# A change to a kernel

A Trainium2 kernel in raw Bass for eight cores. Each change is traced through the code before it is run; then its result is given, and at the end why.

## The inputs

From the reference program:

~~~python
D_MODEL = 2048
BATCH = 1
SEQ = 512
DEPTH = 1
MIX_WIDTH = D_MODEL
GLA_HEADS = 4
GLA_DV = MIX_WIDTH // 2 // GLA_HEADS
GLA_DK = GLA_DV // 2
GLA_RANK = 16
GLA_TAU = 16.0
GLA_CHUNK = 64
ATT_HEADS = 16
ATT_HD = (MIX_WIDTH - GLA_HEADS * GLA_DV) // ATT_HEADS
DILATED_PATTERNS = ((128, 1), (512, 4), (2048, 16))
PEER_NKEYS = 128
PEER_EXPERTS = PEER_NKEYS * PEER_NKEYS
PEER_HEADS = 8
PEER_TOPK = 16
PEER_DQ = 256
PEER_TOKEN_BLOCK = 64
EPS = 1e-6
NEG = -1e30
GLA_QK = GLA_HEADS * GLA_DK
GLA_V = GLA_HEADS * GLA_DV
ATT_W = ATT_HEADS * ATT_HD
IN_SPLITS = (GLA_QK, GLA_QK, GLA_V, GLA_V, GLA_RANK, GLA_RANK, ATT_W, ATT_W, ATT_W)
IN_WIDTH = sum(IN_SPLITS)
kernel_name = "hymba_gla_dilated_peer_encoder"
_drawn_inputs = setup_inputs
def setup_inputs(seed: int = 0) -> dict:
    key = jax.random.key(seed)
    ks = jax.random.split(key, 20)
    nrm = lambda k, shape, scale: jax.random.normal(k, shape, jnp.float32) * scale
    L = DEPTH
    return {
        "x": nrm(ks[0], (BATCH, SEQ, D_MODEL), 1.0),
        "norm1_g": 1.0 + nrm(ks[1], (L, D_MODEL), 0.02),
        "w_in": nrm(ks[2], (L, D_MODEL, IN_WIDTH), D_MODEL ** -0.5),
        "gla_gate_up_f": nrm(ks[3], (L, GLA_RANK, GLA_QK), GLA_RANK ** -0.5),
        "gla_gate_bias_f": nrm(ks[4], (L, GLA_QK), 0.1),
        "gla_gate_up_b": nrm(ks[5], (L, GLA_RANK, GLA_QK), GLA_RANK ** -0.5),
        "gla_gate_bias_b": nrm(ks[6], (L, GLA_QK), 0.1),
        "gla_norm_g": 1.0 + nrm(ks[7], (L, GLA_DV), 0.02),
        "att_norm_g": 1.0 + nrm(ks[8], (L, ATT_W), 0.02),
        "w_out": nrm(ks[9], (L, MIX_WIDTH, D_MODEL), MIX_WIDTH ** -0.5),
        "norm2_g": 1.0 + nrm(ks[10], (L, D_MODEL), 0.02),
        "peer_w_q": nrm(ks[11], (L, D_MODEL, PEER_HEADS * PEER_DQ), D_MODEL ** -0.5),
        "peer_sub_keys": nrm(ks[12], (L, PEER_HEADS, 2, PEER_NKEYS, PEER_DQ // 2), (PEER_DQ // 2) ** -0.5),
        "peer_u": nrm(ks[13], (L, PEER_EXPERTS, D_MODEL), D_MODEL ** -0.5),
        "peer_v": nrm(ks[14], (L, PEER_EXPERTS, D_MODEL), 0.5),
        "final_norm_g": 1.0 + nrm(ks[15], (D_MODEL,), 0.02),
    }
def setup_inputs(seed=0):
    import zlib
    import numpy as np
    out = dict(_drawn_inputs(seed))
    spreads = {}
    factors = {}
    for name, (base, spread) in spreads.items():
        noise = np.random.default_rng([zlib.crc32(name.encode()), seed]).standard_normal(out[name].shape)
        drawn = base * np.exp(spread * noise) if base else spread * noise
        out[name] = __import__('jax').numpy.asarray(drawn.astype(out[name].dtype))
    for name, factor in factors.items():
        out[name] = (out[name] * factor).astype(out[name].dtype)
    return out
~~~

## The kernel

This version passes the check below. Parts that the changes do not touch are left out, as marked.

~~~python
from contextlib import ExitStack
import concourse.bass as bass
import numpy as np
from concourse import mybir
F32 = mybir.dt.float32
F32R = mybir.dt.float32r
U32 = mybir.dt.uint32
ALU = mybir.AluOpType
ACT = mybir.ActivationFunctionType
AX = mybir.AxisListType
CORES = 8
P = 128
# ... lines 13 to 17 left out
D = 2048
KD = D // P
HEADS, DK, DV, RANK = 4, 128, 256, 16
DVT = DV // P
ATT_HEADS, HD = 16, 64
PAIRS = ATT_HEADS // 2
NKEYS, PEER_HEADS, TOPK = 128, 8, 16
# ... lines 25 to 29 left out
BLOCK = 512
QUARTER = 4
XT = KD // QUARTER
LAST = QUARTER - 1
# ... lines 34 to 38 left out
def places(name):
    return tuple(m for m, n in enumerate(ORDER) if n == name)
M_AV, M_GV = (places("av0"), places("av1")), (places("gv0"), places("gv1"))
M_GATE, M_GK, M_AK, M_AB, M_XT = places("gate")[0], places("gk"), places("ak"), places("ab"), places("xt")
M_GQ, M_GR0, M_GR1, M_AQ0, M_AQ1 = OWN_JOBS = (places("gq"), places("gr0"), places("gr1"), places("aq0"), places("aq1"))
OWN_BANKS = (4, 5, 4, 5, 4)
HEAD_BANKS = (3, 0, 1, 2)
M_OG, M_OA, M_Q = places("og"), places("oa"), places("q")[0]
H_END = M_OA[-1]
SPLIT = sorted([M_GATE, *M_GK, *M_AK, *M_AB, *M_XT, *M_AV[0], *M_AV[1]])
# ... lines 49 to 54 stand in the diff
TURN_Q = (M_Q + LAST,) + tuple(min(M_Q + 4 * b + 4, NTILES - 1) for b in range(1, HEAD_BLOCKS))
KEY_Q = (M_Q + LAST,) + tuple(min(M_Q + 4 * b + 5, NTILES - 1) for b in range(1, HEAD_BLOCKS))
WARM_UP = 26
EARLY_DOTS = 4
EIGHT = TOPK // 2
ROUNDS = HEAD_BLOCKS * TOPK
H_BANKS, ATT_BANKS = (0, 1), (2, 3)
N2_BANKS = (6, 7, 0, 1)
GATHERS = [("u", r) for r in range(TOPK)]
for _r in range(ROUNDS - TOPK):
    GATHERS += [("v", _r), ("u", _r + TOPK)]
GATHERS += [("v", _r) for _r in range(ROUNDS - TOPK, ROUNDS)]
C_IDN, C_FOLD = 0, P
C_N1 = 2 * P
C_N2, C_ATT, C_GLA = C_N1 + KD, C_N1 + 2 * KD, C_N1 + 2 * KD + PAIRS
C_SLOPE = C_GLA + DVT
C_EARLIER, C_LATER = C_SLOPE + PAIRS, C_SLOPE + PAIRS + TT
# ... lines 72 to 81 left out
HALF_VALUES = AT * BLOCK
VALUES = HALF_VALUES + 2 * TT * HEADS * OWN
def bank_of(m):
    if m >= M_Q:
        return 2 + (m - M_Q) // 4 % 2
    for job, bank in zip(OWN_JOBS, OWN_BANKS):
        if m in job:
            return bank
    for job, bank in zip(M_GV, (5, 4)):
        if m in job:
            return bank
    if m in M_GK:
        return HEAD_BANKS[M_GK.index(m)]
    if m in M_AK:
        return (3, 2, 4, 4)[M_AK.index(m)]
    return 4
def turn_of(m):
    return LOADS.index(("w", m))
def turn_of_features(i):
    return LOADS.index(("x", i))
FIRST_HALF = KD + D // 2
# ... lines 103 to 138 left out
class Chain:
    def __init__(self, eng, sem):
        self.eng, self.sem, self.n = eng, sem, 0
    def __call__(self, ins):
        self.after(self.mark(ins))
    def mark(self, ins):
        self.n += 1
        ins.then_inc(self.sem, 1)
        return self.n
    def after(self, n):
        self.eng.wait_ge(self.sem, n)
def layer(nc, x_first, x_t, x_tok, x_own, weights, gate_w, peer_u, peer_v, sub_keys, table, gate_up, gate_mask, gate_add, scan_mask, dist, count,
          gain_f, out):
    with ExitStack() as ctx:
        def sb(name, shape, dt=F32):
            return ctx.enter_context(nc.sbuf_tensor(name, shape, dt))
        def sem(name):
            return ctx.enter_context(nc.semaphore(name))
        psum = ctx.enter_context(nc.psum_tensor("psum", [P, 8, T], F32))
        ring = sb("ring", [P, RING, D])
# ... lines 159 to 161 left out
        with nc.sbuf_tensor("w_parts", [P, MORE, D], F32R) as w_parts:
            pass
        ring_more = sb("ring_more", [P, MORE, D])
# ... lines 165 to 173 left out
        y_gla, y_att, y_gained = sb("y_gla", [P, PAIRS, OWN]), own_x[:, 0:PAIRS], own_x[:, PAIRS:KD]
# ... lines 175 to 203 left out
        x_first_t = work[:, 3072:3072 + KD + D]
# ... lines 205 to 221 left out
        x_out, gain_f_t, gain_row = work[:, 0:1024], work[:, 1024:2048], work[0:1, 3072:5120]
# ... lines 223 to 237 left out
        experts = tk(8)[:, 0:ROUNDS].bitcast(U32)
        gates, dots, weight, gelu = [tk(8)[:, 64 * n:64 * n + 64] for n in (1, 2, 3)] + [tk(9)[:, 0:64]]
        top_exp = tk(9)[:, 64:64 + ROUNDS]
        count_up = const[:, C_COUNT:C_COUNT + TOPK]
        small = tk(9)[:, 192:208]
        ss, r2, tk_neg, tk_sum, tk_inv = small[:, 0:2], small[:, 4:5], small[:, 5:6], small[:, 6:7], small[:, 7:8]
        ss_f, r_f, unused_root = small[:, 8:10], small[:, 12:13], small[:, 13:14]
        s_raw = [sem(f"s_raw{n}") for n in range(SLOTS)]
        s_gather = [sem(f"s_gather{n}") for n in range(FIRST_ONCE)]
        s_first_x, s_first_w = [[sem(f"{name}{i}") for i in range(2)] for name in ("s_first_x", "s_first_w")]
        s_first_hi, s_first_lo = sem("s_first_hi"), sem("s_first_lo")
        s_w_hi, s_w_lo, s_tile_done = sem("s_w_hi"), sem("s_w_lo"), sem("s_tile_done")
        s_table, s_gate_tables, s_att_tables, s_late_tables = [sem(n) for n in (
            "s_table", "s_gate_tables", "s_att_tables", "s_late_tables")]
        s_ones, s_act_hi, s_act_lo, s_own_x = sem("s_ones"), sem("s_act_hi"), sem("s_act_lo"), sem("s_own_x")
        s_x_square, s_x_added, s_r_sums, s_inverse, s_rms, s_r_twice = [sem(n) for n in (
            "s_x_square", "s_x_added", "s_r_sums", "s_inverse", "s_rms", "s_r_twice")]
        s_vector_step, s_scalar_step, s_pool_step = sem("s_vector_step"), sem("s_scalar_step"), sem("s_pool_step")
        s_rows_taken, s_turned, s_gq, s_gr, s_silu, s_aq_zero, s_aq = [sem(n) for n in (
            "s_rows_taken", "s_turned", "s_gq", "s_gr", "s_silu", "s_aq_zero", "s_aq")]
        s_gate_taken, s_ext, s_z, s_gate_log, s_la, s_cum, s_decay = [sem(n) for n in (
            "s_gate_taken", "s_ext", "s_z", "s_gate_log", "s_la", "s_cum", "s_decay")]
        s_v_rows, s_decayed, s_scores, s_at_copied, s_at_masked = [sem(n) for n in (
            "s_v_rows", "s_decayed", "s_scores", "s_at_copied", "s_at_masked")]
        s_weighed, s_mix, s_mix_hi, s_mix_lo, s_half_mixed, s_mixed = [sem(n) for n in (
            "s_weighed", "s_mix", "s_mix_hi", "s_mix_lo", "s_half_mixed", "s_mixed")]
        s_head_square, s_head_inverse, s_head_rms, s_gla_y = [sem(n) for n in (
            "s_head_square", "s_head_inverse", "s_head_rms", "s_gla_y")]
        s_ak_taken, s_logits, s_biased, s_max, s_probs, s_probs_turned, s_counted, s_prob_sum = [sem(n) for n in (
            "s_ak_taken", "s_logits", "s_biased", "s_max", "s_probs", "s_probs_turned", "s_counted", "s_prob_sum")]
        s_values, s_y_gained, s_y_att = sem("s_values"), sem("s_y_gained"), sem("s_y_att")
        s_att_square, s_att_sum, s_att_inverse, s_att_rms, s_att_out = [sem(n) for n in (
            "s_att_square", "s_att_sum", "s_att_inverse", "s_att_rms", "s_att_out")]
        s_residual, s_h_part, s_h_rows, s_h_turned, s_h_summed, s_h_gain, s_h_square, s_square_folded, s_n2_turned = [sem(n) for n in (
            "s_residual", "s_h_part", "s_h_rows", "s_h_turned", "s_h_summed", "s_h_gain", "s_h_square", "s_square_folded", "s_n2_turned")]
        s_n2_inverse, s_n2_rms, s_n2, s_q_rows, s_q_turned, s_q_t, s_key_scores, s_key_taken = [sem(n) for n in (
            "s_n2_inverse", "s_n2_rms", "s_n2", "s_q_rows", "s_q_turned", "s_q_t", "s_key_scores", "s_key_taken")]
# ... lines 275 to 282 stand in the diff
        def gathered(eng, g):
            n = FIRST_GATHER + g
            eng.wait_ge(s_gather[place_of(n)], 16 * uses(n))
        def buffer(n):
            p = place_of(n)
            if p >= FIRST_PART:
                part = (*PARTS, *ONCE_PARTS)[p - FIRST_PART]
                return late[:, D * part:D * (part + 1)]
            return ring[:, p] if p < RING else ring_more[:, FREED[p - RING]]
        def features(i):
            return x_first_t[:, KD:KD + D] if i == 0 else buffer(turn_of_features(i))
        def gains_of(k):
            return x_first_t[:, k:k + 1]
        def place_free(eng, n):
# ... lines 297 to 300 left out
            elif last < FIRST_GATHER:
# ... lines 302 to 307 left out
                elif m in SPLIT:
                    eng.wait_ge(s_w_lo, SPLIT.index(m))
                else:
                    eng.wait_ge(s_tile_done, m + 1)
            else:
                what, r = GATHERS[last - FIRST_GATHER]
                eng.wait_ge(s_dot if what == "u" else s_v_round, r + 1)
        @block.sync
        def _(sp):
            for i in range(2):
                c, w = slice(FIRST_HALF * i, FIRST_HALF + D // 2 * i), slice(D // 2 * i, D // 2 * (i + 1))
                sp.dma_start(x_first_t[:, c], x_first[:, c]).then_inc(s_first_x[i], 16)
                sp.dma_start(buffer(0)[:, w], weights[0, :, w]).then_inc(s_first_w[i], 16)
            for n in range(1, FIRST_GATHER):
                place_free(sp, n)
                what, m = LOADS[n]
                if what == "x":
                    src = x_t[m - 1]
                elif m in M_XT:
                    src = x_tok[M_XT.index(m)]
                else:
                    src = gate_w if m == M_GATE else weights[m - sum(t < m for t in (M_GATE, *M_XT))]
# ... lines 330 to 338 stand in the diff
            link = Chain(pool, s_pool_step)
            pool.wait_ge(s_act_lo, QUARTER)
            pool.wait_ge(s_x_square, 2)
            pool.dma_start(up, gate_up).then_inc(s_gate_tables, 16)
            pool.dma_start(gmask, gate_mask).then_inc(s_gate_tables, 16)
            pool.dma_start(gadd, gate_add).then_inc(s_gate_tables, 16)
            pool.dma_start(scan_t, scan_mask).then_inc(s_gate_tables, 16)
# ... lines 346 to 348 left out
                pool.wait_ge(s_at_copied, 2 * (h + 1))
                for b in range(2):
                    for d in range(2):
                        nc.gpsimd.affine_select(out=at[:, b, d], in_=at[:, b, d], compare_op=ALU.is_ge, fill=0.0, base=-1 if b > d else 0,
                                                pattern=[[1 - 2 * d, OWN]], channel_multiplier=2 * d - 1).then_inc(s_at_masked, 1)
            pool.wait_ge(s_mix_lo, HEADS)
            pool.dma_start(dist_t, dist).then_inc(s_att_tables, 16)
# ... lines 356 to 368 stand in the diff
            for g, (what, r) in enumerate(GATHERS):
                n = FIRST_GATHER + g
                pool.wait_ge(s_experts, r // EIGHT + 1)
                place_free(pool, n)
                pool.indirect_dma_start(buffer(n), None, peer_u if what == "u" else peer_v,
                                        bass.IndirectOffsetOnAxis(experts[:, r:r + 1], 0)).then_inc(s_gather[place_of(n)], 16)
        @block.scalar
        def _(eng):
            link = Chain(eng, s_scalar_step)
            def split(m):
                n, w = turn_of(m), SPLIT.index(m)
# ... lines 380 to 383 left out
            def root(dst, inverted, count_of, done):
                eng.wait_ge(inverted, count_of)
                nc.scalar.activation(dst, dst, ACT.Sqrt).then_inc(done, 1)
# ... lines 387 to 394 left out
            def value_rows(b):
                eng.wait_ge(s_rms, 1)
                eng.wait_ge(s_tile_done, M_AV[b][-1] + 1)
                for s in range(AT):
                    nc.scalar.activation(vbuf[:, HALF_VALUES * b + BLOCK * s:HALF_VALUES * b + BLOCK * (s + 1)], psum[:, s], ACT.Copy, scale=r_tok[:, s:s + 1]).then_inc(s_v_rows, 1)
            def gate_logs(h):
# ... lines 401 to 405 left out
                link(nc.scalar.activation(la, la, ACT.Exp, scale=-1.0))
                nc.scalar.activation(la, la, ACT.Ln, bias=1.0).then_inc(s_gate_log, 1)
            def gate_exps(h):
# ... lines 409 to 413 left out
                for d in range(2):
                    block = in_time(decay[:, n, T * d:T * d + P])
                    link.mark(nc.scalar.activation(grow[:, d], block, ACT.Exp, bias=mid[:, n, 0, d:d + 1], scale=-1.0 / TAU))
                    last = link.mark(nc.scalar.activation(q_local[:, d], in_time(decay[:, n, T * d:T * d + P])[:, 0], ACT.Exp, bias=mid[:, n, 1, d:d + 1], scale=1.0 / TAU))
                link.after(last)
                nc.scalar.activation(decay[:, n], decay[:, n], ACT.Exp, scale=1.0 / TAU).then_inc(s_decay, 1)
            def copy_at(h):
# ... lines 421 to 425 left out
                for b in range(2):
                    nc.scalar.activation(at[:, b], psum[0:OWN, HEAD_BANKS[h], HALF * b:HALF * b + P].rearrange("p (d q) -> p d q", q=OWN),
                                         ACT.Copy, scale=r_twice[0:OWN, 2 * b:2 * b + 1]).then_inc(s_at_copied, 1)
# ... lines 429 to 436 left out
            def head_rows(b):
                root(g_r[:, b:b + 1], s_head_inverse, b + 1, s_head_rms)
                eng.wait_ge(s_head_rms, b + 1)
                nc.scalar.activation(rows[:, 0:256], psum[:, bank_of(M_GV[b][0]), 0:DV], ACT.Copy, scale=g_r[:, b:b + 1]).then_inc(s_rows_taken, 1)
# ... lines 441 to 443 left out
            def top_exps(b):
                eng.wait_ge(s_top, b + 1)
                nc.scalar.activation(top_exp[:, TOPK * b:TOPK * (b + 1)], top, ACT.Exp, bias=tk_neg, scale=r2, accum_out=tk_sum).then_inc(s_top_exp, 1)
            def squares(i):
                if i:
                    eng.wait_ge(s_x_added, i)
                nc.scalar.activation(sq, features(i), ACT.Square).then_inc(s_x_square, 1)
            def features_hi(k):
                nc.scalar.activation(act_hi[:, k], features(k // QUARTER)[:, BLOCK * (k % QUARTER):BLOCK * (k % QUARTER + 1)],
                                     ACT.Copy, scale=gains_of(k)).then_inc(s_act_hi, 1)
            eng.wait_ge(s_ones, 1)
            nc.scalar.activation(a_r, ones[:, 0:1], ACT.Copy)
            for n in range(2):
                eng.wait_ge(s_first_x[n], 16)
                for i in (2 * n, 2 * n + 1):
                    features_hi(i)
                eng.wait_ge(s_first_w[n], 16)
                for i in (2 * n, 2 * n + 1):
# ... lines 462 to 474 stand in the diff
            value_rows(0)
            gate_logs(0)
            split(M_GK[1])
            gate_exps(0)
            gate_logs(1)
            take_rows(0)
            split(M_GK[2])
# ... lines 482 to 511 left out
            split(M_AK[0])
            value_rows(1)
            split(M_AK[1])
# ... lines 515 to 517 left out
            split(M_AK[2])
            exps(1)
            split(M_AK[3])
# ... lines 521 to 523 left out
            for i in range(1, QUARTER):
                split(M_AB[i])
            for a in range(ALONE, PAIRS):
                exps(a)
            root(a_r, s_att_inverse, 1, s_att_rms)
            for i in range(2):
                eng.wait_ge(s_h_rows, i + 1)
                if i:
# ... lines 532 to 539 stand in the diff
                        eng.wait_ge(s_q_turned, b) if b else eng.wait_ge(s_turned, len(OWN_JOBS) + 2)
                        nc.scalar.copy(rows[:, :], psum[:, bank_of(M_Q + 4 * b)]).then_inc(s_q_rows, 1)
                        if 1 <= b < 3:
                            top_exps(b - 1)
                    if m == TURN_Q[b]:
                        eng.wait_ge(s_q_turned, b + 1)
                        if b:
# ... lines 547 to 552 stand in the diff
                            nc.scalar.activation(n2[:, BLOCK * j:BLOCK * (j + 1)], psum[:, N2_BANKS[j]], ACT.Copy, scale=r2).then_inc(s_n2, 1)
            for b in range(HEAD_BLOCKS):
                if b < 2:
                    top_exps(2 + b)
                c = slice(TOPK * b, TOPK * (b + 1))
                eng.wait_ge(s_dot, TOPK * (b + 1))
                nc.scalar.activation(gelu[:, c], dots[:, c], ACT.Gelu).then_inc(s_gelu, 1)
            for i in range(2):
                eng.wait_ge(s_gain_spread, i + 1)
                nc.scalar.copy(gain_f_t[:, BLOCK * i:BLOCK * (i + 1)], psum[:, 2 + i]).then_inc(s_gain_rows, 1)
            eng.wait_ge(s_n2_rms, 1)
            nc.scalar.activation(unused_root, r2, ACT.Sqrt)
            for i in range(2):
                eng.wait_ge(s_v_round, ROUNDS + i)
                if i:
# ... lines 568 to 573 stand in the diff
                return [w[:, SPLIT.index(m) % 2].rearrange("p (k c) -> p k c", c=columns) for w in (w_hi, w_lo)]
            def column_tile(m):
                hi, lo = parts(m, P)
                o = psum[:, bank_of(m)]
                if m == M_GATE:
                    for k in range(KD):
                        between(m, k)
                        nc.tensor.matmul(o, hi[:, k], act_hi[:, k], start=(k == 0), stop=False)
# ... lines 582 to 592 left out
            def four_columns_tile(m, q):
                hi, lo = parts(m, BLOCK)
                for i in range(QUARTER):
                    between(m, i)
                    k = QUARTER * q + i
                    for j in (3, 0, 1, 2):
                        o, c = psum[:, AB_BANKS[j], 0:SEEN], slice(P * j, P * (j + 1))
                        if k == 0:
                            pe.wait_ge((s_biased, s_counted, s_y_att, s_ak_taken)[j], ALONE)
# ... lines 602 to 605 left out
            def row_tile(m, q):
                hi, lo = parts(m, BLOCK)
# ... lines 608 to 620 left out
            def mixed_tile(m):
                hi, lo = parts(m, BLOCK)
                j = M_XT.index(m)
                for f in range(QUARTER):
# ... lines 625 to 627 left out
                    o, c = psum[:, 6 + f // 2, 256 * (f % 2):256 * (f % 2 + 1)], slice(P * f, P * (f + 1))
# ... lines 629 to 635 left out
            def own_tile(m, first, last_part, features, bank, tokens):
                landed(pe, turn_of(m))
                tile_in = buffer(turn_of(m)).rearrange("p (k c) -> p k c", c=BLOCK)
# ... lines 639 to 643 left out
            def head_values(m, b, q):
                landed(pe, turn_of(m))
                tile_in = buffer(turn_of(m)).rearrange("p (k c) -> p k c", c=BLOCK)
                for i in range(QUARTER):
                    for e in range(2):
                        c = 256 * i + OWN * (2 * b + e)
                        last = nc.tensor.matmul(psum[OWN * e:OWN * (e + 1), bank_of(m), 0:DV], mixed(q)[:, c:c + OWN],
                                                tile_in[:, i, DV * e:DV * (e + 1)], start=(q == 0 and i == 0), stop=(q == LAST and i == LAST))
                last.then_inc(s_tile_done, 1)
            def out_tile(m, y, banks, first, closed):
                landed(pe, turn_of(m))
                tile_in = buffer(turn_of(m))
                for i in range(2):
                    for e in range(2):
                        c = 2 * e + i
                        last = nc.tensor.matmul(psum[OWN * e:OWN * (e + 1), banks[i]], y, tile_in[:, BLOCK * c:BLOCK * (c + 1)],
# ... lines 660 to 667 left out
            def before(m):
# ... lines 669 to 676 left out
                elif m == M_GR1[0]:
                    pe.wait_ge(s_gq, 1)
                elif m == M_AQ0[0]:
# ... lines 680 to 693 left out
                elif m == M_AK[1]:
                    pe.wait_ge(s_v_rows, 2 * AT)
                elif m == M_AK[2]:
                    pe.wait_ge(s_gla_y, 2)
                elif m == M_AK[3]:
# ... lines 699 to 702 left out
                    pe.wait_ge(s_gla_y, 2)
                elif m in M_OA:
                    if m == M_OA[0]:
                        pe.wait_ge(s_ak_taken, 2)
                    pe.wait_ge(s_y_gained, M_OA.index(m) + 1)
                elif M_Q <= m < M_Q + QUARTER:
                    pe.wait_ge(s_h_gain, m - M_Q + 1)
                elif m > M_Q + 4 and (m - M_Q) % 4 == 0:
                    pe.wait_ge(s_q_rows, (m - M_Q) // 4 - 1)
            def between(m, k):
                if m == LAST and k == LAST:
                    sum_squares()
                elif m == M_GK[0] and k == 6:
                    z(0)
                elif m == M_GK[1] and k == 3:
                    turn(0)
                elif m == M_GK[1] and k == 13:
                    z(2)
                elif m == M_GK[1] and k == 14:
                    scores(0)
                elif m == M_GK[2] and k == 5:
# ... lines 724 to 728 left out
                elif m == M_GK[3] and k == 9:
                    turn(1)
                elif m == M_AV[1][0] and k == 1:
                    turn(2)
                elif m == M_XT[2] and k == 2:
                    turn(3)
                elif m == M_AV[1][1] and k == 1:
# ... lines 736 to 754 stand in the diff
                elif m == M_OG[2]:
                    pair_a(3)
                elif m == M_OA[2]:
                    pair_b(3)
                elif m == M_OG[3]:
                    pair_c(3)
                elif m == M_OA[3]:
# ... lines 762 to 787 left out
            def tile(m):
                if m in SPLIT[1:]:
                    pe.wait_ge(s_w_lo, SPLIT.index(m))
                before(m)
                if m == M_GATE or m in M_GK or m in M_AK:
                    column_tile(m)
                elif m in M_AB:
                    four_columns_tile(m, M_AB.index(m))
                elif m in M_XT:
                    mixed_tile(m)
                elif m in M_OG:
                    k = M_OG.index(m)
                    out_tile(m, y_gla[:, k], H_BANKS, k == 0, k == PAIRS - 1)
                elif m in M_OA:
                    a = M_OA.index(m)
                    out_tile(m, y_gained[:, a], ATT_BANKS, a == 0, a == PAIRS - 1)
                elif m >= M_Q:
                    q = (m - M_Q) % 4
                    own_tile(m, q == 0, q == LAST, K_ORDER[q], bank_of(m), lambda k: h_gain[:, k])
                else:
                    for job in M_AV:
                        if m in job:
                            row_tile(m, job.index(m))
                    for b, job in enumerate(M_GV):
                        if m in job:
                            head_values(m, b, job.index(m))
                    for job, bank in zip(OWN_JOBS, OWN_BANKS):
                        if m in job:
                            q = job.index(m)
                            own_tile(m, q == 0, q == LAST, q, bank, lambda k: own_x[:, k])
# ... lines 818 to 832 left out
            def z(h):
# ... lines 834 to 836 left out
                c = slice(DK * h, DK * (h + 1))
# ... lines 838 to 856 left out
            def pair_b(a):
                pe.wait_ge(s_probs, a + 1)
                if a == ALONE:
                    pe.wait_ge(s_ak_taken, ALONE + 2)
# ... lines 861 to 865 left out
            def pair_c(a):
                pe.wait_ge(s_counted, a + 1)
                if a == ALONE:
                    pe.wait_ge(s_ak_taken, ALONE + 3)
                if a:
                    pe.wait_ge(s_y_att, a)
                else:
                    pe.wait_ge(s_v_rows, 2 * AT)
                    pe.wait_ge(s_gla_y, 1)
                def probs(s, e):
                    return prob_t[a % 2][:, P * s + OWN * e:P * s + OWN * (e + 1)]
                halves = [slice(HD * e, HD * (e + 1)) for e in range(2)]
# ... lines 878 to 885 stand in the diff
                    for s in range(AT):
                        for e, half in enumerate(halves):
                            last = nc.tensor.matmul(psum[half, 5, OWN:2 * OWN], ones[:, 0:HD], probs(s, e), start=(s == 0), stop=(s == AT - 1))
                last.then_inc(s_values, 1)
            def turn_h(i):
                pe.wait_ge(s_h_rows, i + 1)
                for f in range(4):
                    c = BLOCK * i + P * f
                    last = nc.tensor.matmul(psum[:, 6 + i, P * f:P * (f + 1)], h_rows[:, c:c + P], idn, start=True, stop=True)
                last.then_inc(s_h_turned, 1)
            def sum_h(i):
                pe.wait_ge(s_n2, 3 + i)
                nc.tensor.matmul(psum[:, H_BANKS[i]], idn, h_rows[:, BLOCK * i:BLOCK * (i + 1)], start=True, stop=False).then_inc(s_h_summed, 1)
# ... lines 899 to 904 left out
            def across_halves(sums, done):
                for i in range(2):
                    last = nc.tensor.matmul(psum[:, 4, BLOCK - 1:BLOCK], fold, sums[:, i:i + 1], start=(i == 0), stop=(i == 1))
                last.then_inc(done, 1)
            def keep_busy(n):
                for _ in range(n):
                    nc.tensor.matmul(psum[:, 7, 0:P], ones[:, :], ones[:, :], start=True, stop=True)
            pe.wait_ge(s_ones, 1)
            keep_busy(WARM_UP)
# ... lines 914 to 928 stand in the diff
                        pe.wait_ge(s_q_t, b + 1)
                        pe.wait_ge(s_late_tables, 16)
                        if b:
                            pe.wait_ge(s_key_taken, b)
                        for e in range(2):
                            for c in range(2):
                                to = 256 * (b % 2) + NKEYS * c
                                last = nc.tensor.matmul(psum[OWN * e:OWN * (e + 1), 5, to:to + NKEYS],
# ... lines 937 to 942 stand in the diff
                if m == KEY_Q[1]:
                    for i in range(2):
                        sum_h(i)
            pe.wait_ge(s_gain_f, 16)
            pe.wait_ge(s_q_rows, HEAD_BLOCKS)
            for i in range(2):
                for e in range(2):
                    c = 2 * e + i
                    last = nc.tensor.matmul(psum[OWN * e:OWN * (e + 1), 2 + i], ones[0:1, 0:OWN], gain_row[:, BLOCK * c:BLOCK * (c + 1)], start=True, stop=True)
                last.then_inc(s_gain_spread, 1)
            for g, (what, r) in enumerate(GATHERS):
# ... lines 954 to 960 left out
                for i in range(2):
                    for e in range(2):
                        c = 2 * e + i
                        last = nc.tensor.matmul(psum[OWN * e:OWN * (e + 1), H_BANKS[i]], spread[:, b % 2, k], v_rows[:, BLOCK * c:BLOCK * (c + 1)],
                                                start=False, stop=(r == ROUNDS - 1))
                    if i or r == ROUNDS - 1:
                        last.then_inc(s_v_round, 1)
            pe.wait_ge(s_x2_square, 2)
            across_halves(ss_f, s_x2_folded)
        @block.vector
        def _(dve):
            link = Chain(dve, s_vector_step)
            def rest(m):
                w = SPLIT.index(m)
                dve.wait_ge(s_w_hi, w)
                if m == M_GATE:
# ... lines 977 to 982 left out
            def inverse(ms, width, dst, done):
                link(nc.vector.tensor_scalar(dst, ms, 1.0 / width, EPS, ALU.mult, ALU.add))
                nc.vector.reciprocal(dst, dst).then_inc(done, 1)
# ... lines 986 to 988 left out
            def decays(h):
# ... lines 990 to 1002 left out
                for c, near in enumerate((NEAR_1, NEAR_2)):
# ... lines 1004 to 1041 left out
            def mix_low(h):
                dve.wait_ge(s_mix_hi, h + 1)
                c = slice(OWN * h, OWN * (h + 1))
                nc.vector.tensor_tensor(mix_lo[:, :, c], mix, mix_hi[:, :, c].bitcast(F32), ALU.subtract).then_inc(s_mix_lo, 1)
            def own_queries(b):
                dve.wait_ge(s_turned, 4 + b)
                for e in range(2):
                    r = slice(HD * e, HD * (e + 1))
# ... lines 1050 to 1053 left out
            def add_squares(i):
                dve.wait_ge(s_x_square, i + 1)
                link(nc.vector.tensor_tensor(sq[:, 0:2 * T], sq[:, 0:2 * T], sq[:, 2 * T:4 * T], ALU.add))
                if i:
                    link(nc.vector.tensor_tensor(sq_sum, sq_sum, sq[:, 0:T], ALU.add))
                    last = nc.vector.tensor_tensor(sq_sum, sq_sum, sq[:, T:2 * T], ALU.add)
                else:
                    last = nc.vector.tensor_tensor(sq_sum, sq[:, 0:T], sq[:, T:2 * T], ALU.add)
                last.then_inc(s_x_added, 1)
                dve.wait_ge(s_x_added, i + 1)
            def features_lo(k):
                dve.wait_ge(s_act_hi, k + 1)
                nc.vector.scalar_tensor_tensor(
                    out=act_lo[:, k], in0=features(k // QUARTER)[:, BLOCK * (k % QUARTER):BLOCK * (k % QUARTER + 1)],
                    scalar=gains_of(k), in1=act_hi[:, k].bitcast(F32), op0=ALU.mult, op1=ALU.subtract).then_inc(s_act_lo, 1)
            for n in range(2):
                dve.wait_ge(s_first_x[n], 16)
                for i in (2 * n, 2 * n + 1):
                    features_lo(i)
                dve.wait_ge(s_first_w[n], 16)
                for i in (2 * n, 2 * n + 1):
# ... lines 1075 to 1086 stand in the diff
                found = []
                for values, cut, best, where in searches:
                    apart()
                    found.append(link.mark(nc.vector.max(best[:, 0:EIGHT], values)))
                for (values, cut, best, where), n in zip(searches, found):
                    link.after(n)
                    apart()
# ... lines 1094 to 1109 left out
            def expert_ids(b, c):
                c8, n = slice(EIGHT * c, EIGHT * (c + 1)), EIGHT * (c + 1)
# ... lines 1112 to 1121 left out
            def route(b):
                dve.wait_ge(s_key_scores, b + 1)
                c16 = slice(TOPK * b, TOPK * (b + 1))
# ... lines 1125 to 1129 left out
                few = pair_cut[:, 0:EIGHT * EIGHT]
                link(nc.vector.tensor_tensor(few.rearrange("p (a b) -> p a b", b=EIGHT), val[:, 0, 0:EIGHT].unsqueeze(2).broadcast_to([P, EIGHT, EIGHT]),
                                             val[:, 1, 0:EIGHT].unsqueeze(1).broadcast_to([P, EIGHT, EIGHT]), ALU.add))
                if b:
                    dve.wait_ge(s_top_exp, b)
                apart()
                link(nc.vector.max(top[:, 0:EIGHT], few))
# ... lines 1137 to 1142 stand in the diff
                                             val[:, 1].unsqueeze(1).broadcast_to([P, TOPK, TOPK]), ALU.add))
                apart()
                link(nc.vector.match_replace(pair_cut, top[:, 0:EIGHT], pair_sum, LOW))
                apart()
                link(nc.vector.max(top[:, EIGHT:TOPK], pair_cut))
                apart()
                link(nc.vector.max_index(place[:, EIGHT:TOPK], top[:, EIGHT:TOPK], pair_cut))
                expert_ids(b, 1)
                if b == 0:
                    dve.wait_ge(s_n2_rms, 1)
                nc.vector.tensor_scalar(tk_neg, top[:, 0:1], -1.0, r2, ALU.mult, ALU.mult).then_inc(s_top, 1)
# ... lines 1154 to 1165 left out
            def mixed_rows(j):
                for i in range(2):
                    dve.wait_ge(s_tile_done, M_XT[j] + 1) if i else dve.wait_ge(s_half_mixed, j + 1)
                    k = QUARTER * j + 2 * i
                    nc.vector.tensor_tensor(mixed(j)[:, BLOCK * i:BLOCK * (i + 1)].rearrange("p (k q) -> p k q", k=2),
                                            psum[:, 6 + i].rearrange("p (k q) -> p k q", k=2),
                                            across(const[:, C_N1 + k:C_N1 + k + 2], 256), ALU.mult).then_inc(s_mixed, 1)
            def head_inverse(b):
                dve.wait_ge(s_head_square, b + 1)
                inverse(g_r[:, b:b + 1], DV, g_r[:, b:b + 1], s_head_inverse)
# ... lines 1176 to 1184 left out
            def take_keys(a):
                if a < ALONE:
                    dve.wait_ge(s_tile_done, M_AK[a] + 1)
                    bank = bank_of(M_AK[a])
                else:
                    dve.wait_ge(s_tile_done, M_AB[-1] + 1)
                    bank = AB_BANKS[a - ALONE]
                if 2 <= a < ALONE + 2:
# ... lines 1193 to 1204 left out
            def count_probs(a):
                dve.wait_ge(s_probs_turned, a + 1)
                if a >= 2:
                    dve.wait_ge(s_values, a - 1)
# ... lines 1209 to 1211 left out
            def values(a):
                dve.wait_ge(s_values, a + 1)
# ... lines 1214 to 1222 left out
                else:
                    link(nc.vector.tensor_tensor(pair_sq, y_att[:, a], y_att[:, a], ALU.mult))
                    last = nc.vector.tensor_tensor(att_sq, att_sq, pair_sq, ALU.add)
                    link(last) if a < PAIRS - 1 else last.then_inc(s_att_square, 1)
            rest(M_GATE)
            dve.wait_ge(s_r_sums, 1)
            link.mark(nc.vector.tensor_scalar(r_bc, psum[:, 5], 1.0 / D, EPS, ALU.mult, ALU.add))
            link(nc.vector.tensor_scalar(r_tok, psum[:, 6, 0:TT], 1.0 / D, EPS, ALU.mult, ALU.add))
# ... lines 1231 to 1238 left out
            dve.wait_ge(s_tile_done, M_GATE + 1)
            dve.wait_ge(s_gate_tables, 64)
            nc.vector.tensor_tensor(in_time(ext), stored(psum[:, bank_of(M_GATE)]), stored(r_bc), ALU.mult).then_inc(s_gate_taken, 1)
# ... lines 1242 to 1291 left out
            rest(M_AK[0])
            gla_out(0)
            rest(M_AK[1])
# ... lines 1295 to 1299 left out
            rest(M_AK[2])
# ... lines 1301 to 1303 left out
            rest(M_AK[3])
# ... lines 1305 to 1318 left out
            for a in range(ALONE, PAIRS):
# ... lines 1320 to 1334 left out
            for i in range(2):
                part = x_res[:, BLOCK * i:BLOCK * (i + 1)]
                nc.vector.tensor_tensor(part, psum[:, H_BANKS[i]], part, ALU.add).then_inc(s_h_part, 1)
            dve.wait_ge(s_att_sum, 1)
            inverse(psum[:, 5, P:P + 1], ATT_HEADS * HD, a_r, s_att_inverse)
            dve.wait_ge(s_att_rms, 1)
            dve.wait_ge(s_h_part, 2)
            for i in range(2):
                dve.wait_ge(s_tile_done, H_END + 1) if i else dve.wait_ge(s_att_out, 1)
                c = slice(BLOCK * i, BLOCK * (i + 1))
                nc.vector.scalar_tensor_tensor(out=h_rows[:, c], in0=psum[:, ATT_BANKS[i]], scalar=a_r, in1=x_res[:, c],
                                               op0=ALU.mult, op1=ALU.add).then_inc(s_h_rows, 1)
# ... lines 1347 to 1354 stand in the diff
            for b in range(HEAD_BLOCKS):
                if b == 1:
                    route(3)
                for g, (what, r) in enumerate(GATHERS):
                    if what == "u" and r // TOPK == b:
                        if r == EARLY_DOTS:
                            route(2)
                        gathered(dve, g)
                        row = buffer(FIRST_GATHER + g)
                        nc.vector.scalar_tensor_tensor(out=row, in0=row, scalar=1.0, in1=n2, op0=ALU.mult, op1=ALU.mult,
                                                       accum_out=dots[:, r:r + 1]).then_inc(s_dot, 1)
                c16 = slice(TOPK * b, TOPK * (b + 1))
                dve.wait_ge(s_gelu, b + 1)
                dve.wait_ge(s_gates, b + 1)
                link(nc.vector.tensor_tensor(weight[:, c16], gelu[:, c16], gates[:, c16], ALU.mult))
                if b >= 2:
# ... lines 1371 to 1384 stand in the diff
def quarter_tiles(w):
    n = w.shape[1] // BLOCK
    return w.reshape(4, QUARTER, P, n, BLOCK).transpose(3, 0, 2, 1, 4).reshape(n, 4, P, D)
def weight_tiles(a):
    w_in = a["w_in"][0]
    qk, vg, att = HEADS * DK, HEADS * DV, ATT_HEADS * HD
    at = np.cumsum([0, qk, qk, vg, vg, RANK, RANK, att, att, att])
    gq, gk, gv, gr, gf, gb, aq, ak, av = [w_in[:, at[n]:at[n + 1]] for n in range(9)]
    tiles = np.empty((NTILES, P, D), np.float32)
    tiles[list(M_GK)] = column_tiles(gk)
    tiles[list(M_AK)] = column_tiles(ak[:, :BLOCK])
    tiles[list(M_AB)] = quarter_tiles(ak[:, BLOCK:])[0]
# ... lines 1397 to 1400 left out
    tiles[[*M_OG, *M_OA]] = a["w_out"][0].reshape(KD, P, D)
    tiles[M_Q:] = quarter_tiles(a["peer_w_q"][0])[:, list(K_ORDER)].reshape(16, P, D)
    return np.ascontiguousarray(tiles[[m for m in range(NTILES) if m not in M_XT and m != M_GATE]])
def core_tables(core, a):
# ... lines 1405 to 1408 left out
    before = start - 2 * np.arange(1, pairs_before + 1)
# ... lines 1410 to 1418 left out
    earlier, after = local < start, local >= start + BLOCK_TOKENS
# ... lines 1420 to 1426 left out
    gate, up = np.zeros((D, P), np.float32), np.zeros((P, HEADS * DK), np.float32)
# ... lines 1428 to 1455 left out
def layout(a):
    x = a["x"][0]
    col = lambda v: v.reshape(-1, P).T
    slopes = (2.0 ** (-8.0 * np.arange(1, ATT_HEADS + 1) / ATT_HEADS)).astype(np.float32).reshape(PAIRS, 2)
    eye = np.eye(P, dtype=np.float32)
    half = np.eye(OWN, dtype=np.float32)
    shared = {
        "weights": weight_tiles(a), "peer_u": a["peer_u"][0], "peer_v": a["peer_v"][0],
        "sub_keys": np.ascontiguousarray(a["peer_sub_keys"][0].reshape(2 * PEER_HEADS, NKEYS, P).transpose(2, 0, 1).reshape(P, 2 * PEER_HEADS * NKEYS)),
        "gain_f": a["final_norm_g"].reshape(1, D)}
    cores = []
    for c in range(CORES):
        order, earlier, later, back, own = core_tables(c, a)
# ... lines 1469 to 1472 left out
        cores.append({
            **shared, **own, "table": np.ascontiguousarray(table), "x_own": np.concatenate([x[order[:OWN], :D // 2], x[order[:OWN], D // 2:]]),
            "x_first": np.ascontiguousarray(np.concatenate([col(a["norm1_g"][0]), tiles[0]], axis=1)), "x_t": np.ascontiguousarray(tiles[1:]),
            "x_tok": np.ascontiguousarray(x[order].reshape(TT, P, XT, BLOCK).transpose(2, 1, 0, 3).reshape(XT, P, TT * BLOCK))})
# ... lines 1477 to 1479 left out
def kernel(**inputs):
# ... lines 1481 to 1485 left out
    out = nc.dram_tensor("out", (P, D // 2), F32, kind="ExternalOutput").ap()
    layer(nc, *args, out)
    r = run_bass_kernel_spmd(nc, cores, core_ids=list(range(CORES)))
    rows = np.empty((T, D), np.float32)
    for c in range(CORES):
        own = BLOCK_TOKENS * (c // 2) + c % 2 + 2 * np.arange(OWN)
        rows[own[::-1] if c % 2 else own] = r.results[c]["out"].reshape(2, OWN, D // 2).transpose(1, 0, 2).reshape(OWN, D)
    return rows.reshape(1, T, D)
~~~

## The check

Each version is built for the chip and then run in the instruction-level simulator with its race detector on. The run must end, and the outputs must be finite and agree with the reference within bounds. A version can fail by a data race, a semaphore race, a deadlock, NaN or inf, wrong values, a read of memory that it has not written, or a refusal by the build. The simulator fills memory that was never written with NaN and refuses most reads of bytes that still belong to an earlier tile.

## Change 1, to the kernel above

~~~diff
--- before.py
+++ after.py
@@ -49,6 +49,7 @@
 LOADS = ([("w", 0)] + [(what, i) for i in range(1, XT) for what in ("w", "x")]
          + [("w", m) for m in range(XT, NTILES)])
 ALONE = len(M_AK)
+POOL_SUMS = (0, 3, 5, 6)
 AB_BANKS = (6, 7, 5, 4)
 HEAD_BLOCKS = PEER_HEADS // 2
 K_ORDER = (0, 2, 1, 3)
@@ -275,8 +276,8 @@
         s_apart, s_top, s_top_exp, s_experts, s_gates = [sem(n) for n in (
             "s_apart", "s_top", "s_top_exp", "s_experts", "s_gates")]
         s_dot, s_gelu, s_spread, s_v_round = [sem(n) for n in ("s_dot", "s_gelu", "s_spread", "s_v_round")]
-        s_x2_square, s_x2_folded, s_f_inverse, s_f_rms, s_final, s_gain_f, s_gain_spread, s_gain_rows, s_out = [sem(n) for n in (
-            "s_x2_square", "s_x2_folded", "s_f_inverse", "s_f_rms", "s_final", "s_gain_f", "s_gain_spread", "s_gain_rows", "s_out")]
+        s_x2_square, s_x2_folded, s_f_inverse, s_f_rms, s_final, s_final_2, s_gained, s_gain_f, s_gain_spread, s_gain_rows, s_out = [sem(n) for n in (
+            "s_x2_square", "s_x2_folded", "s_f_inverse", "s_f_rms", "s_final", "s_final_2", "s_gained", "s_gain_f", "s_gain_spread", "s_gain_rows", "s_out")]
         block = ctx.enter_context(nc.Block())
         def landed(eng, n):
             eng.wait_ge(s_raw[place_of(n)], 16 * uses(n))
@@ -330,9 +331,8 @@
                 sp.dma_start(buffer(n), src).then_inc(s_raw[place_of(n)], 16)
             sp.wait_ge(s_tile_done, NTILES)
             sp.dma_start(gain_row, gain_f).then_inc(s_gain_f, 16)
-            for i in range(2):
-                sp.wait_ge(s_final, i + 1)
-                sp.dma_start(out[:, BLOCK * i:BLOCK * (i + 1)], x_out[:, BLOCK * i:BLOCK * (i + 1)]).then_inc(s_out, 16)
+            sp.wait_ge(s_final, 1)
+            sp.dma_start(out[:, 0:BLOCK], x_out[:, 0:BLOCK]).then_inc(s_out, 16)
             sp.wait_ge(s_out, 32)
         @block.gpsimd
         def _(pool):
@@ -356,13 +356,13 @@
             pool.dma_start(work[:, 2560:2560 + AT * OWN], count).then_inc(s_att_tables, 16)
             pool.wait_ge(s_tile_done, M_GV[1][-1] + 1)
             pool.dma_start(x_res, x_own).then_inc(s_residual, 16)
-            for a in range(PAIRS - 1):
-                if a == ALONE:
+            for n, a in enumerate(POOL_SUMS):
+                if n == 2:
                     pool.wait_ge(s_tile_done, M_AB[2] + 1)
                     pool.dma_start(late[:, 4096:6144], sub_keys).then_inc(s_late_tables, 16)
                 pool.wait_ge(s_counted, a + 1)
-                if a:
-                    pool.wait_ge(s_values, a)
+                if n:
+                    pool.wait_ge(s_values, POOL_SUMS[n - 1] + 1)
                 p = prob_t[a % 2]
                 link(nc.gpsimd.tensor_tensor(prob_sum, p[:, 0:P], p[:, P:2 * P], ALU.add))
                 nc.gpsimd.tensor_tensor(prob_sum, prob_sum, p[:, 2 * P:3 * P], ALU.add).then_inc(s_prob_sum, 1)
@@ -462,13 +462,13 @@
                     c = slice(BLOCK * i, BLOCK * (i + 1))
                     nc.scalar.copy(w_hi[:, 0, c], buffer(0)[:, c]).then_inc(s_first_hi, 1)
             eng.dma_start(const[:, :], table).then_inc(s_table, 16)
-            squares(0)
             for i in range(1, XT):
                 split(i)
                 landed(eng, turn_of_features(i))
                 for k in range(QUARTER * i, QUARTER * (i + 1)):
                     features_hi(k)
-                squares(i)
+                squares(i - 1)
+            squares(LAST)
             split(M_GATE)
             root(r_all[:, :], s_inverse, 1, s_rms)
             split(M_GK[0])
@@ -532,8 +532,6 @@
                     eng.wait_ge(s_h_square, i)
                 nc.scalar.activation(junk, h_rows[:, BLOCK * i:BLOCK * (i + 1)], ACT.Square, accum_out=ss[:, i:i + 1]).then_inc(s_h_square, 1)
             for m in range(M_Q, NTILES):
-                if m == M_Q + 1:
-                    root(r2, s_n2_inverse, 1, s_n2_rms)
                 for b in range(HEAD_BLOCKS):
                     if m == M_Q + 4 * b + LAST:
                         eng.wait_ge(s_tile_done, m + 1)
@@ -547,6 +545,7 @@
                             eng.wait_ge(s_key_scores, b)
                         nc.scalar.copy(q_t, psum[:, 4, 0:256]).then_inc(s_q_t, 1)
                     if m == KEY_Q[b] and b == 0:
+                        root(r2, s_n2_inverse, 1, s_n2_rms)
                         eng.wait_ge(s_n2_rms, 1)
                         for j in range(4):
                             eng.wait_ge(s_n2_turned, j + 1)
@@ -568,6 +567,11 @@
                     eng.wait_ge(s_x2_square, i)
                 nc.scalar.activation(junk, psum[:, H_BANKS[i]], ACT.Square, accum_out=ss_f[:, i:i + 1]).then_inc(s_x2_square, 1)
             root(r_f, s_f_inverse, 1, s_f_rms)
+            eng.wait_ge(s_f_rms, 1)
+            eng.wait_ge(s_gained, 2)
+            nc.scalar.activation(x_out[:, BLOCK:2 * BLOCK], x_out[:, BLOCK:2 * BLOCK], ACT.Copy, scale=r_f).then_inc(s_final_2, 1)
+            eng.wait_ge(s_final_2, 1)
+            eng.dma_start(out[:, BLOCK:2 * BLOCK], x_out[:, BLOCK:2 * BLOCK]).then_inc(s_out, 16)
         @block.tensor
         def _(pe):
             def parts(m, columns):
@@ -736,19 +740,19 @@
                     turn(4)
                 elif m == M_AV[1][3] and k == 2:
                     turn_heads(0)
-                elif m == M_AK[1] and k == 5:
+                elif m == M_AK[1] and k == 7:
                     turn_heads(1)
                 for a in range(ALONE - 1):
                     if m == M_AK[a + 1] and k == 2 and a:
                         pair_a(a)
-                    if m == M_AK[a + 1] and k == (7 if a else 3):
+                    if m == M_AK[a + 1] and k == (7 if a else 5):
                         pair_b(a)
-                    if m == M_AK[a + 1] and k == (14 if a else 10):
+                    if m == M_AK[a + 1] and k == (14 if a else 12):
                         pair_c(a)
             def after(m):
                 if m == M_GQ[1]:
                     z(1)
-                elif m == M_AQ0[1]:
+                elif m == M_GR1[3]:
                     scores(3)
                 elif m == M_GV[1][2]:
                     pair_a(0)
@@ -878,8 +882,8 @@
                 for s in range(AT):
                     for e, half in enumerate(halves):
                         nc.tensor.matmul(psum[half, 5, 0:OWN], av[:, a // 4, s, a % 4, half], probs(s, e), start=(s == 0), stop=(s == AT - 1))
-                if a < PAIRS - 1:
-                    pe.wait_ge(s_prob_sum, a + 1)
+                if a in POOL_SUMS:
+                    pe.wait_ge(s_prob_sum, POOL_SUMS.index(a) + 1)
                     for e, half in enumerate(halves):
                         last = nc.tensor.matmul(psum[half, 5, OWN:2 * OWN], ones[:, 0:HD], prob_sum[:, OWN * e:OWN * (e + 1)], start=True, stop=True)
                 else:
@@ -914,15 +918,12 @@
             for m in range(NTILES):
                 tile(m)
                 after(m)
-                if m == M_Q + 1:
-                    pe.wait_ge(s_h_square, 2)
-                    across_halves(ss, s_square_folded)
                 for b in range(HEAD_BLOCKS):
                     if m == TURN_Q[b]:
                         pe.wait_ge(s_q_rows, b + 1)
                         if b:
                             pe.wait_ge(s_q_t, b)
-                        else:
+                        if b == 1:
                             pe.wait_ge(s_n2_inverse, 1)
                         folded(psum[:, 4]).then_inc(s_q_turned, 1)
                     if m == KEY_Q[b]:
@@ -937,6 +938,9 @@
                                                         q_t[:, OWN * (2 * e + c):OWN * (2 * e + c + 1)], keys[:, 2 * (2 * b + e) + c],
                                                         start=True, stop=True)
                         last.then_inc(s_key_scores, 1)
+                        if b == 0:
+                            pe.wait_ge(s_h_square, 2)
+                            across_halves(ss, s_square_folded)
                 if m == KEY_Q[0] + 1:
                     for j in range(4):
                         turn_n2(j)
@@ -1075,12 +1079,12 @@
                     dve.wait_ge(s_first_hi, i + 1)
                     c = slice(BLOCK * i, BLOCK * (i + 1))
                     nc.vector.tensor_tensor(w_lo[:, 0, c], buffer(0)[:, c], w_hi[:, 0, c].bitcast(F32), ALU.subtract).then_inc(s_first_lo, 1)
-            add_squares(0)
             for i in range(1, XT):
                 rest(i)
                 for k in range(QUARTER * i, QUARTER * (i + 1)):
                     features_lo(k)
-                add_squares(i)
+                add_squares(i - 1)
+            add_squares(LAST)
             def apart():
                 dve.sem_inc(s_apart, 1)
             def best_eight(searches):
@@ -1137,6 +1141,9 @@
                 apart()
                 link(nc.vector.max_index(place[:, 0:EIGHT], top[:, 0:EIGHT], few))
                 expert_ids(b, 0)
+                if b == 0:
+                    dve.wait_ge(s_square_folded, 1)
+                    inverse(psum[:, 4, BLOCK - 1:BLOCK], D, r2, s_n2_inverse)
                 next_eight(searches)
                 link.mark(nc.vector.tensor_copy(idx_f[:, :, EIGHT:TOPK], idx[:, :, EIGHT:TOPK]))
                 link(nc.vector.tensor_tensor(pair_sum.rearrange("p (a b) -> p a b", b=TOPK), val[:, 0].unsqueeze(2).broadcast_to([P, TOPK, TOPK]),
@@ -1347,8 +1354,6 @@
             for i in range(2):
                 for e in range(2):
                     gained_h(i, e)
-            dve.wait_ge(s_square_folded, 1)
-            inverse(psum[:, 4, BLOCK - 1:BLOCK], D, r2, s_n2_inverse)
             for b in range(2):
                 route(b)
             dve.wait_ge(s_n2, 4)
@@ -1371,14 +1376,16 @@
                     dve.wait_ge(s_v_round, TOPK * (b - 1))
                 nc.vector.tensor_tensor(spread[:, b % 2], fold[:, 0:OWN].unsqueeze(1).broadcast_to([P, TOPK, OWN]),
                                         across(weight[:, c16], OWN), ALU.mult).then_inc(s_spread, 1)
+            dve.wait_ge(s_gain_rows, 2)
+            for i in range(2):
+                c = slice(BLOCK * i, BLOCK * (i + 1))
+                dve.wait_ge(s_v_round, ROUNDS + i)
+                nc.vector.tensor_tensor(x_out[:, c], psum[:, H_BANKS[i]], gain_f_t[:, c], ALU.mult).then_inc(s_gained, 1)
             dve.wait_ge(s_x2_folded, 1)
             inverse(psum[:, 4, BLOCK - 1:BLOCK], D, r_f, s_f_inverse)
             dve.wait_ge(s_f_rms, 1)
-            dve.wait_ge(s_gain_rows, 2)
-            for i in range(2):
-                c = slice(BLOCK * i, BLOCK * (i + 1))
-                nc.vector.scalar_tensor_tensor(out=x_out[:, c], in0=psum[:, H_BANKS[i]], scalar=r_f, in1=gain_f_t[:, c],
-                                               op0=ALU.mult, op1=ALU.mult).then_inc(s_final, 1)
+            dve.wait_ge(s_gained, 1)
+            nc.vector.tensor_scalar(x_out[:, 0:BLOCK], x_out[:, 0:BLOCK], r_f, None, ALU.mult).then_inc(s_final, 1)
 def column_tiles(w):
     n = w.shape[1] // P
     return w.reshape(KD, P, n, P).transpose(2, 1, 0, 3).reshape(n, P, D)
~~~

### Trace

**Step 1, the hunks in order.**
- `POOL_SUMS = (0, 3, 5, 6)` is a new list.
- Two semaphores, `s_final_2` and `s_gained`, are new.
- SP stores only half 0 and still waits `s_out` for 32.
- Pool forms `prob_sum` for four pairs instead of seven. The `sub_keys` load moves to `n == 2`.
- Scalar runs `squares(i - 1)` one group late, moves `root(r2)` to `KEY_Q[0]`, and scales and stores half 1.
- PE moves `pair_b(0)`, `turn_heads(1)`, `pair_c(0)` and `scores(3)`, branches on `POOL_SUMS`, and moves `across_halves(ss, …)` (bank 4, column 511) behind the first key scores.
- Vector delays `add_squares`, moves the `r2` inverse into `route(0)`, and multiplies by the gain before the RMS is known.

**Step 2, delayed squares.** Can Scalar and Vector block each other? Scalar runs split 1, hi 4..7, squares(0), split 2, hi 8..11, squares(1), split 3, hi 12..15, squares(2), squares(3). Vector runs rest 1, lo 4..7, add_squares(0), rest 2, and so on.
- squares(1) waits `s_x_added` 1. add_squares(0) supplies it, needing `s_x_square` 1 and hi 4..7, both earlier on Scalar.
- rest(2) follows add_squares(0), whose square precedes split(2) on Scalar.
- The last trip, squares(3), waits for 3, which add_squares(2) gives before add_squares(3) asks for square 4.

`sq` is not overwritten early, since each later square waits for the previous sum. Features 0 stay in `x_first_t` longer. Pool's table loads wait `s_x_square` 2, which lies behind squares(0) in the new order too. The `x` branch of `place_free` is left out. The printed waits make no cycle.

**Step 3, pool sums.** By hand: n=0, a=0 waits `s_counted` 1. n=1, a=3 waits `s_counted` 4 and `s_values` 1. n=2, a=5 waits `s_counted` 6 and `s_values` 4. n=3, a=6 waits `s_counted` 7 and `s_values` 6. PE waits `s_prob_sum` 1, 2, 3, 4 at a = 0, 3, 5, 6, so the counts agree.

Can `prob_sum` be overwritten while PE reads it? `s_values` at `POOL_SUMS[n - 1] + 1` is that pair's completed matmul, so no. Can `prob_t[a % 2]` be overwritten under Pool? `count_probs` waits `s_values` a−1, and for a summed pair that increment follows PE's `s_prob_sum` wait. Pairs 1, 2 and 4 have no Pool reader.

Those pairs use the accumulation over `ones`, `start=(s == 0)`, in bank 5 columns 64 to 127. The two halves lie in different partition quadrants, and the value group there is already finished. The Trainium skill's PSUM page says `first_mm` clears bits, not data, so the value columns survive.

**Step 4, the sub_keys load.** It waits `M_AB[2]` before Pool serves pair 5. Would PE need pair 3's sum while Pool sits there? Pair 3 is n=1, served earlier, and `M_AB` itself waits `s_y_att` for 4. Pairs 5 and 6 come after `M_AB`. That closes the cycle question.

**Step 5, PE positions.** Inside `M_AK[1]` the order goes from 3, 5, 10 to 5, 7, 12: `pair_b(0)`, `turn_heads(1)`, `pair_c(0)`, unchanged. `scores(3)` now follows `M_GR1[3]`. Its waits and the Scalar order around head 3 are left out. Nothing printed makes head 3's decays wait for a tile between `M_GR1[3]` and `M_AQ0[1]`. This remains an open but small risk of a hang.

**Step 6, the second norm.** At m = `M_Q+3`, Scalar copies rows (`s_q_rows` 1). PE folds into bank 4 (`s_q_turned` 1). Scalar copies `q_t` (`s_q_t` 1). PE writes key scores into bank 5 (`s_key_scores` 1), then waits `s_h_square` 2, which Scalar gave before this loop, and writes bank 4 column 511. Vector in `route(0)` waits `s_key_scores` 1, does the first eight, waits `s_square_folded`, inverts and increments `s_n2_inverse`. Scalar's `root` gives `s_n2_rms`, and Vector reads `r2` only after `dve.wait_ge(s_n2_rms, 1)`.

No wait points backwards. Bank 4 passes from the Scalar read to the PE write through `s_q_t`, and from the Vector read to the next fold, at `M_Q+8`, through `s_n2_inverse` under `if b == 1`. The first fold lost its inverse wait, but `before(M_Q+3)` waits `s_h_gain` 4, behind Vector's earlier bank 4 work.

**Step 7, the ending.** The last round increments `s_v_round` to 64 after bank 0 and 65 after bank 1. Vector waits 64, multiplies bank 0 by the gain, then waits 65 for bank 1. So PE has finished with each bank before its read, and `gain_f_t` is covered by `s_gain_rows` 2.

Scalar waits the same values and reads the same banks for `ACT.Square`. Earlier, Vector came after `s_x2_folded`; now nothing orders the two reads. Neither changes the data, so no value hazard exists. The Trainium skill's PSUM page does say that two engines reading one bank and quadrant together raise a collision on hardware. This is the one real fault found against the chip. Whether a race detector counts two reads is not shown. A detector looking for conflicting accesses needs a write.

Half 1: Vector writes `x_out[:, 512:1024]`, Scalar waits `s_gained` 2 and `s_f_rms` 1, scales in place, and stores after `s_final_2`. Half 0: Vector waits `s_gained` 1 and `s_f_rms`, scales, and SP stores after `s_final` 1. The halves are disjoint. `s_out` is awaited only at 32, the sum of both stores, so no partial count is mistaken.

`x_out` is written earlier than before, and the address of `junk` is not printed, so that overlap stays unknown. Operand forms are legal: one PSUM input in `tensor_tensor`, and a `[P,1]` scalar in `tensor_scalar`. The product is the same up to rounding.

**Step 8, weighing.** Semaphore counts, cycles and values close on the printed lines. The riskiest access is Vector's read of `psum[:, H_BANKS[i]]` beside Scalar's square. `dve.wait_ge(s_v_round, ROUNDS + i)` orders it after PE's writes, which closes the conflict with a write; only read against read remains. If the simulator judged bank sharing by two readers, that would be met first, as a data race. A hang from `scores(3)` ranks second. The forecast is a pass, with that reservation.

Verdict before the run: it passes the check (chance of passing: 69 in 100).

### Result

The version failed with a data race.

~~~text
PsumBankConflict: PSUM bank conflict (core 0): Activation READ(psum) and the earlier DVE READ(psum) both use PSUM bank 0, partitions 0-31, and nothing orders them: the earlier instruction is DVE instruction #511 and engine Activation is only synchronized with DVE instructions through #510.
Prior Instruction I-4556 : DVE TensorTensor wait:S[s_v_round]>=64 out=[dt.float32@work_set:[[6656, 128], [1, 512]]] in=[dt.float32@psum_set:[[4096, 128], [1, 512]], dt.float32@work_set+1024:[[6656, 128], [1, 512]]] op=AluOpType.mult  update:S[s_gained]++1
Current Instruction I-1252 : ACT Activation wait:S[s_v_round]>=64 out=[dt.float32@work_set+5504:[[6656, 128], [1, 512]], dt.float32@vbuf_set+3528:[[3584, 128], [1, 1]]] in=[dt.float32@psum_set:[[4096, 128], [1, 512]], 0, 1, 0] func=ActivationFunctionType.Square  update:S[s_x2_square]++1
~~~

## Trying a fix

Step 7 found this fault: DVE #511, the gain multiply under `s_v_round` 64, and the Activation `Square` both read bank 0. A wait on `s_x2_square` for i + 1 before each Vector read orders both banks and leaves the norm chain alone.

~~~diff
--- before.py
+++ after.py
@@ -1381,4 +1381,5 @@
                 c = slice(BLOCK * i, BLOCK * (i + 1))
                 dve.wait_ge(s_v_round, ROUNDS + i)
+                dve.wait_ge(s_x2_square, i + 1)
                 nc.vector.tensor_tensor(x_out[:, c], psum[:, H_BANKS[i]], gain_f_t[:, c], ALU.mult).then_inc(s_gained, 1)
             dve.wait_ge(s_x2_folded, 1)
~~~

Vector now reads bank i only after Scalar's square of it has completed, and the squares wait for nothing that Vector gives later, so no cycle arises. The message puts `junk` at 5504 of `work`, clear of `x_out` at 0 to 1023. The remaining risk is a later fault hidden behind this one, in the scaling or the two stores, whose waits close on the printed lines. A pass is likely. Chance of passing: 92 in 100.

The patched version passed the check.

The run confirms that ordering the two reads closes the conflict; the patched version was not run on a chip. The patch cures the fault and gives up the overlap of multiply and square on one bank. "leaves the norm chain alone" is false: Vector's `r_f` inverse stands behind the bank 1 multiply, which now starts only after the second square. A wait on `s_gained` for i + 1 before square i would also order each pair of reads; that version was not run.

## Why change 1 failed

Reads by two engines of one PSUM bank and quadrant collide when they overlap in time, and here nothing kept them apart. The rule comes from the message and from the Trainium skill's PSUM page, which measured status 1004 and wrong data for overlapping ScalarE and VectorE reads. Before the change, Vector waited for `s_x2_folded`, which PE gives only behind `pe.wait_ge(s_x2_square, 2)`, so both squares were over.

The trace in hindsight. Step 7 found the pair and named the collision on hardware, yet also wrote "Neither changes the data, so no value hazard exists". That is false by the same page, which reports that colliding readers mostly get wrong data. The same step went on, "A detector looking for conflicting accesses needs a write", a rule taken from nowhere. The result files exactly this pair of reads, with no write to the bank in it, under a data race.

Step 8 then lowered the fault to a reservation. The two identical waits on `s_v_round`, with no semaphore passing between Scalar's square and Vector's multiply, were enough to settle it before the run.

The counts 64 and 65 in step 7 are right, and so are the pool counts in step 3. The second possibility, a hang from `scores(3)` after `M_GR1[3]`, did not show: the patched version leaves that placement alone and passes the simulator. On a chip it is not run.

To carry over. When a change replaces a late wait with an earlier one before a PSUM read or write, check that every other engine's access to that bank and quadrant, reads included, is ordered with it. A shared wait on the producer does not order two readers, and their overlap on one bank and quadrant is a collision.
